# A change to a kernel

A Trainium2 kernel in Tile for eight cores. Each change is traced through the code before it is run; then its result is given, and at the end why.

## The inputs

From the reference program:

~~~python
D_MODEL = 1024
BATCH = 1
SEQ = 512
DEPTH = 2
GRID_W = 64
CTX_LEN = 256
HEAD_DIM = 64
NORM_EPS = 1e-6
POOL_WIDTH = D_MODEL // 4
POOL_WINDOWS = (2, 4, 8, 16)
POOL_GROUP = POOL_WIDTH // 4
GLA_WIDTH = D_MODEL // 4
GLA_DK = 64
GLA_DV = 64
GLA_HEADS = GLA_WIDTH // GLA_DV
GLA_GATE_RANK = 16
GLA_GATE_NORM = 16.0
GLA_CHUNK = 64
ATTN_WIDTH = D_MODEL // 2
ATTN_Q_HEADS = ATTN_WIDTH // HEAD_DIM
ATTN_KV_HEADS = ATTN_Q_HEADS // 4
ATTN_KV_WIDTH = ATTN_KV_HEADS * HEAD_DIM
Q_BLOCK = 128
ROPE_THETA = 10000.0
MLP_HIDDEN = 4 * D_MODEL
IN_SIZES = (POOL_WIDTH,
            GLA_HEADS * GLA_DK, GLA_HEADS * GLA_DK,
            GLA_WIDTH, GLA_WIDTH,
            GLA_GATE_RANK, GLA_GATE_RANK,
            ATTN_WIDTH, ATTN_KV_WIDTH, ATTN_KV_WIDTH)
IN_WIDTH = sum(IN_SIZES)
MIX_WIDTH = POOL_WIDTH + GLA_WIDTH + ATTN_WIDTH
kernel_name = "hybrid_pool_gla_gqa_prefix_dit"
_drawn_inputs = setup_float32
def setup_float32(seed: int = 0) -> dict:
    key = jax.random.key(0)
    ks = jax.random.split(key, 20)
    D = D_MODEL
    nrm = lambda k, shape, scale: jax.random.normal(k, shape, jnp.float32) * scale
    return {
        "x": nrm(ks[0], (BATCH, SEQ, D), 1.0),
        "c": nrm(ks[1], (BATCH, D), 1.0),
        "ctx": nrm(ks[2], (BATCH, CTX_LEN, D), 1.0),
        "c_ctx": nrm(ks[3], (D,), 1.0),
        "w_mod": nrm(ks[4], (DEPTH, D, 6 * D), 0.5 * D ** -0.5),
        "b_mod": nrm(ks[5], (DEPTH, 6 * D), 0.01),
        "g_mix": 1.0 + nrm(ks[6], (DEPTH, D), 0.05),
        "w_in": nrm(ks[7], (DEPTH, D, IN_WIDTH), D ** -0.5),
        "w_pool": nrm(ks[8], (DEPTH, 4, POOL_GROUP, POOL_GROUP), POOL_GROUP ** -0.5),
        "s_pool": 1.0 + nrm(ks[9], (DEPTH, POOL_WIDTH), 0.1),
        "w_gate": nrm(ks[10], (DEPTH, 2, GLA_GATE_RANK, GLA_HEADS * GLA_DK), GLA_GATE_RANK ** -0.5),
        "b_gate": nrm(ks[11], (DEPTH, 2, GLA_HEADS * GLA_DK), 0.1),
        "g_gla": 1.0 + nrm(ks[12], (DEPTH, GLA_DV), 0.05),
        "g_q": 1.0 + nrm(ks[13], (DEPTH, HEAD_DIM), 0.05),
        "g_k": 1.0 + nrm(ks[14], (DEPTH, HEAD_DIM), 0.05),
        "w_out": nrm(ks[15], (DEPTH, MIX_WIDTH, D), MIX_WIDTH ** -0.5),
        "g_mlp": 1.0 + nrm(ks[16], (DEPTH, D), 0.05),
        "w_up": nrm(ks[17], (DEPTH, D, MLP_HIDDEN), D ** -0.5),
        "w_down": nrm(ks[18], (DEPTH, MLP_HIDDEN, D), MLP_HIDDEN ** -0.5),
        "g_final": 1.0 + nrm(ks[19], (D,), 0.05),
    }
def setup_float32(seed=0):
    import zlib
    import numpy as np
    out = dict(_drawn_inputs(seed))
    spreads = {}
    factors = {'ctx': 2.845,
     'g_mix': 3.336,
     's_pool': 3.017,
     'b_gate': 8.0,
     'g_gla': 8.0,
     'g_q': 8.0,
     'g_k': 8.0,
     'g_mlp': 3.409}
    for name, (base, spread) in spreads.items():
        noise = np.random.default_rng([zlib.crc32(name.encode()), seed]).standard_normal(out[name].shape)
        drawn = base * np.exp(spread * noise) if base else spread * noise
        out[name] = __import__('jax').numpy.asarray(drawn.astype(out[name].dtype))
    for name, factor in factors.items():
        out[name] = (out[name] * factor).astype(out[name].dtype)
    return out
def setup_inputs():
    return {k: jnp.asarray(v).astype(jnp.bfloat16) for k, v in setup_float32(0).items()}
~~~

## The kernel

This version passes the check below. Parts that the changes do not touch are left out, as marked.

~~~python
import math
import numpy as np
from concourse import mybir
import concourse.bass as bass
RG = [list(range(8))]
F32, F16, BF16 = mybir.dt.float32, mybir.dt.float16, mybir.dt.bfloat16
U16 = mybir.dt.uint16
ACTF = mybir.ActivationFunctionType
ALU = mybir.AluOpType
AX = mybir.AxisListType
CORES = ("core_a", "core_b", "hbm")
SC = 16.0
# ... lines 13 to 26 left out
def _tables():
# ... lines 28 to 40 left out
    band = np.zeros((4, 128, 5, 128), np.float32)
    for g, w in enumerate((2, 4, 8, 16)):
        n = 384
        tt = np.arange(n)
        lo = np.clip(tt - w // 2, 0, n - 1)
# ... lines 46 to 48 left out
        band[g] = np.stack([b(0, 1), b(2, 1), b(0, 0), b(1, 1), b(2, 2)], 1)
    mask = np.zeros((128, 6, 64), np.uint16)
# ... lines 51 to 53 left out
    same = (jj // 64) == (ii // 64)
# ... lines 55 to 58 left out
    g4 = np.concatenate([ch * (jc <= 31), ch * (jc > 31)], 1)
    f16 = np.float16
    return dict(cossin=cossin.astype(f16),
                ri=np.concatenate([rot, ident, trif, trib, g4], 1).astype(f16),
                band=band.astype(f16).reshape(4, 128, 640), mask=mask.reshape(128, 384))
def kernel(tc, ins, outs):
    nc = tc.nc
    V, S, T, G, Y = nc.vector, nc.scalar, nc.tensor, nc.gpsimd, nc.sync
    tb = {k: nc.inline_tensor(v, name="tb_" + k) for k, v in _tables().items()}
    pid = nc.partition_id()
    h, e, kvh = pid // 2, pid % 2, pid // 4
    S.preload_act_table_set("natural_log_exp_and_others")
# ... lines 71 to 83 stand in the diff
        vec = ct("vec", [20, 128], BF16)
        wm, wi = {}, {}
        wo = [ct(f"wo{l}", [128, 8, 128], BF16) for l in range(2)]
        wu, wd = {}, {}
        wg = ct("wg", [32, 2, 128], BF16)
        bg = ct("bg", [1, 2, 4, 128], BF16)
        wp = ct("wp", [128, 2, 32], BF16)
        gfb = ct("gfb", [128, 128], BF16)
        cossin = ct("cossin", [128, 2, 512], F16)
# ... lines 93 to 100 stand in the diff
            w, r = wi[l], ins["w_in"][l].rearrange("(k p) c -> p k c", p=128)
            q.dma_start(out=w[:, :, 0:32], in_=r[:, :, 1280:1312])
            q.dma_start(out=w[:, :, 32:64], in_=r[:, :, bass.ds(pid * 32 + 1024, 32)])
            for s in range(3):
                q.dma_start(out=w[:, :, 64 + 64 * s:128 + 64 * s], in_=r[:, :, bass.ds(h * 64 + 256 * s, 64)])
            q.dma_start(out=w[:, :, 256:320], in_=r[:, :, bass.ds(pid * 64 + 1312, 64)])
            for s in range(2):
# ... lines 108 to 171 stand in the diff
            t = ct(name, [128, 1], F32)
            V.memset(t[:], val)
            return t
# ... lines 175 to 190 stand in the diff
        A = ct("A", [128, 6, 64], BF16)
        T2 = ct("T2", [128, 12, 64], BF16)
        a1, a2 = ct("a1", [128, 12], F32), ct("a2", [128, 12], F32)
        Af = A[:].rearrange("p t i -> p (t i)")
        f, b = slice(0, 64), slice(64, 128)
        ex = ct("ex", [16, 128], F32)
        V.tensor_scalar(out=ex[:], in0=cc[:], scalar1=-80.0, scalar2=None, op0=ALU.max)
        S.activation(ex[:], ex[:], ACTF.Exp, scale=-1.0)
        S.activation(ex[:], ex[:], ACTF.Ln, bias=1.0)
# ... lines 200 to 210 stand in the diff
        bmf = lambda l, j: vT[:, 6 * l + j:6 * l + j + 1]
        spf = lambda l: vT[0:32, 18 + l:19 + l]
# ... lines 213 to 215 left out
        V.tensor_scalar(out=gxs[:].rearrange("p a b -> p (a b)"), in0=vT[:, 12:16], scalar1=1.0 / SC, scalar2=None, op0=ALU.mult)
        mods = ct("mods", [128, 2, 6, 2], F32)
# ... lines 218 to 224 stand in the diff
                if j in (1, 4):
                    V.tensor_scalar(out=gsc[:, l, j // 4, :], in0=mods[:, l, j, :], scalar1=1.0,
                                    scalar2=gxs[:, j // 4, l:l + 1], op0=ALU.add, op1=ALU.mult)
        isc = lambda grp: 1 if grp[0] >= 512 else 0
# ... lines 229 to 232 left out
        def xslab(X, l, which, grp):
            w, nt = grp[1], grp[1] // 128
            slab = st("slab", [128, w + 2 * nt], F16, bufs=2)
# ... lines 236 to 242 stand in the diff
            return slab
        co = [None, None, 0]
# ... lines 245 to 257 left out
        def rstats(ssv, nt, scale, odt):
            ms = st("ms", [128, 4], bufs=2)
            V.tensor_reduce(out=ms[:, 0:nt], in_=ssv.rearrange("p r (t z) -> p t r z", z=2), axis=AX.XY, op=ALU.add)
            ln = st("lnms", [128, 4], bufs=2)
            S.activation(ln[:, 0:nt], ms[:, 0:nt], ACTF.Ln, bias=c_eps[:], scale=scale)
            r = st("rt%d" % (odt == F16), [128, 4], odt, bufs=2)
            S.activation(r[:, 0:nt], ln[:, 0:nt], ACTF.Exp, bias=c_ln16[:], scale=-0.5)
            return ln, r
        def rpipe(xg, grp):
            c0, w = grp
# ... lines 268 to 274 stand in the diff
                T.matmul(pd[0:2, c], lhsT=stdz[:, t0 + t, :], rhs=idf, start=True, stop=True)
            rB = st("rB", [128, w], bufs=2)
            S.copy(rB[:], pr[:, 0:w])
            stdr = st("stdr", [2, w], F16, bufs=2)
# ... lines 279 to 285 stand in the diff
            V.tensor_copy(sw[:], pw[0:2, :])
            return sw
        def prefix(l, grp, xg, shw):
# ... lines 289 to 337 stand in the diff
                V.tensor_tensor(out=g12[b, es], in0=a2[b, 10:7:-1], in1=a1[b, 11:8:-1], op=ALU.add)
            else:
                es = slice(4, 12)
                V.tensor_tensor(out=g12[f, 4:5], in0=a1[f, 0:1], in1=a2[f, 11:12], op=ALU.add)
# ... lines 342 to 382 stand in the diff
            ts = slice(t0, t0 + nt)
# ... lines 384 to 458 stand in the diff
            else:
                V.tensor_scalar(out=tc_[:], in0=u2[:, cs], scalar1=gqk(l), scalar2=None, op0=ALU.mult)
                src = tc_[:]
            V.tensor_tensor(out=KT[0:64, cs], in0=src[64:128, :], in1=rq[64:128, :], op=ALU.mult)
            if needq:
                V.tensor_tensor(out=QT[0:64, cs], in0=src[0:64, :], in1=rq[0:64, :], op=ALU.mult)
        def attend(l, grp, mixt):
            c0, w = grp
            isctx = c0 >= 512
# ... lines 468 to 492 stand in the diff
                S.activation(pr_[:], pst[:], ACTF.Exp, scale=0.125)
                for i, kt in enumerate(pair):
                    T.matmul(pO[:, 0:256], lhsT=va[:, kt, :], rhs=pr_[:, i * 256:(i + 1) * 256], start=kt == 4, stop=kt == kts[-1][1])
            rec = st("rec", [128, 256])
            S.activation(rec[b, :], pO[b, 0:256], ACTF.Ln)
            S.activation(rec[b, :], rec[b, :], ACTF.Exp, scale=-1.0)
            V.tensor_tensor(out=mixt[b, :], in0=pO[f, 0:256], in1=rec[b, :], op=ALU.mult)
# ... lines 500 to 511 stand in the diff
                    srcs.append((t - 1, 0))
                if t < nt - 1:
                    srcs.append((t + 1, 1))
                for i, (s_, bi) in enumerate(srcs):
                    T.matmul(py[0:32, t * 128:(t + 1) * 128], lhsT=pw[:, s_, :], rhs=band[:, bi, :], start=i == 0, stop=i == len(srcs) - 1)
            for m0, mt in mixt:
                n = mt.shape[1]
# ... lines 519 to 525 stand in the diff
            V.scalar_tensor_tensor(out=X2[:], in0=p[:, 0:w], scalar=mods[:, l, 2, isc(grp):isc(grp) + 1], in1=X, op0=ALU.mult, op1=ALU.add)
            return X2
        def mlp(l, grp, xg2, shw2):
            c0, w = grp
            rB, stdr = rpipe(xg2, grp)
            r2g = st("r2g", [128, w], bufs=3)
# ... lines 532 to 538 stand in the diff
                rl_ = st("relu", [128, w], bufs=2)
                S.activation(rl_[:], p[:, 0:w], ACTF.Relu)
# ... lines 541 to 547 stand in the diff
                    V.tensor_copy(hp[:, m, :], p[:, 0:w])
                else:
                    S.copy(hp[:, m, :], p[:, 0:w])
# ... lines 551 to 557 stand in the diff
            V.tensor_tensor(out=X3[:], in0=p[:, 0:w], in1=r2g[:], op=ALU.mult)
            V.tensor_tensor(out=X3[:], in0=X3[:], in1=X2[:], op=ALU.add)
            return X3
        def rx(name, w, dt=F16, bufs=1, tag=None):
            return st(name, [128, 8, w], dt, bufs=bufs, tag=tag)
        GR = {"C": CTX, "A": HA, "B": HB}
        xg0 = {"C": rx("xg0C", 260, tag="xgC"), "L": rx("xg0L", 520, tag="xgL")}
        xg1 = {g: rx("xg1" + g, 260) for g in "CAB"}
        mg0 = {g: rx("mg0" + g, 256, tag="mg" + g) for g in "CAB"}
        xm0 = {g: rx("xm0" + g, 260, tag="xm" + g) for g in "CAB"}
        hr0 = {g: rx("hr0" + g, 256, BF16, tag="hr" + g) for g in "CAB"}
# ... lines 569 to 575 stand in the diff
            c0, w = grp
            for t in range(w // 128):
                T.transpose(px[i][:, t * 128:(t + 1) * 128], xin[:, c0 // 128 + t, :], idb[:])
            slabs[g] = xslab(px[i][:, 0:w], 0, 0, grp)
            send(xg0[g][:], slabs[g][:], repeat=AGP)
        X["C"] = st("X0C", [128, 256])
        S.copy(X["C"][:], px[0][:, 0:256])
        XL = st("X0L", [128, 512])
        S.copy(XL[:], px[1][:])
        def send_shift(l):
            s = st("shs", [128, 4], F16, bufs=2)
            V.tensor_copy(s[:, 0:2], mods[:, l, 0, :])
            V.tensor_copy(s[:, 2:4], mods[:, l, 3, :])
# ... lines 589 to 594 stand in the diff
            c = st("ctab", [128, 2, 512], F16)
            G.tensor_scalar(out=c[:], in0=cossin[:], scalar1=gqk(l), scalar2=None, op0=ALU.mult)
            return c
# ... lines 598 to 639 stand in the diff
        send(hr0["C"][:], hp["C"][:], rearrange=A2AP)
        for g in "AB":
# ... lines 642 to 644 left out
        do_mod(1, (1, 0, 3, 2, 4, 5))
        send_shift(1)
        X["C"] = mlp_sum(CTX, hr0["C"], r2g["C"], X2["C"], "X1C")
        slab = xslab(X["C"][:], 1, 0, CTX)
        send(xg1["C"][:], slab[:], repeat=AGP)
# ... lines 650 to 653 left out
        prefix(1, CTX, xg1["C"], shw)
# ... lines 655 to 657 left out
            send(xg1[g][:], slab[:], repeat=AGP)
        close_collective()
# ... lines 660 to 666 stand in the diff
        mg1 = {g: rx("mg1" + g, 256, tag="mg" + g) for g in "AB"}
        xm1 = {g: rx("xm1" + g, 260, tag="xm" + g) for g in "AB"}
        hr1 = {g: rx("hr1" + g, 256, BF16, tag="hr" + g) for g in "AB"}
        fg = {"A": rx("fgA", 260, tag="xgC"), "B": rx("fgB", 260, tag="xgL")}
        open_collective([*mg1.values(), *xm1.values(), *hr1.values(), *fg.values()], 8)
# ... lines 672 to 682 stand in the diff
        shw2 = shiftw(shc[1], 2, wu[1], "shw2")
# ... lines 684 to 692 left out
        for g in "AB":
            X3 = mlp_sum(GR[g], hr1[g], r2g[g], X2[g], "X1" + g)
# ... lines 695 to 702 stand in the diff
                T.matmul(pq[:, t:t + 1], lhsT=x2[:, c], rhs=onecol[:], start=True, stop=True)
            V.scalar_tensor_tensor(out=fs[:, 0:256].rearrange("p (t f) -> p t f", f=128), in0=pxo[:, 0:256].rearrange("p (t f) -> p t f", f=128),
                                   scalar=1.0 / SC, in1=gfb[:].unsqueeze(1).to_broadcast([128, 2, 128]), op0=ALU.mult, op1=ALU.mult)
            put_ss(fs[:, 256:260], pq[:, 0:2])
# ... lines 707 to 709 left out
        for i, g in enumerate("AB"):
            ln, r = rstats(fg[g][:, :, 256:260].bitcast(BF16), 2, 1.0 / 1024, F32)
            for t in range(2):
                ot = st("ot", [128, 1024], BF16, bufs=2, tag="hid")
                oo = ot[:].rearrange("p (r f) -> p r f", f=128)
                src = fg[g][:, :, t * 128:(t + 1) * 128]
                if t:
                    S.activation(oo, src, ACTF.Copy, scale=r[:, t:t + 1])
# ... lines 718 to 720 left out
~~~

## The check

Each version is built for the chip and then run in the instruction-level simulator with its race detector on. The run must end, and the outputs must be finite and agree with the reference within bounds. A version can fail by a data race, a semaphore race, a deadlock, NaN or inf, wrong values, a read of memory that it has not written, or a refusal by the build. The simulator fills memory that was never written with NaN and refuses most reads of bytes that still belong to an earlier tile. Tile gives a tile its slot at its first write; tiles of one tag take their slots in the order in which the code first writes them, while other ready work may be reordered; a deadlock over slots is found when the kernel is built.

## Change 1, to the kernel above

~~~diff
--- before.py
+++ after.py
@@ -71,13 +71,13 @@
     LAT, CTX = (0, 512), (512, 256)
     HA, HB = (0, 256), (256, 256)
     with tc.sbuf_pool(name="cst", bufs=1) as cp, tc.sbuf_pool(name="wk", bufs=1) as wk, \
-            tc.psum_pool(name="pm", bufs=8) as pm:
+            tc.psum_pool(name="pm", bufs=2) as pm:
         def ct(name, shape, dt=F32):
             return cp.tile(shape, dt, name=name)
         def st(name, shape, dt=F32, bufs=1, tag=None):
             return wk.tile(shape, dt, name=name, tag=tag or name, bufs=bufs)
-        def ps(name, shape=(128, 512), dt=F32):
-            return pm.tile(list(shape), dt, name=name, tag="ps")
+        def ps(name, tag, shape=(128, 512), dt=F32):
+            return pm.tile(list(shape), dt, name=name, tag=tag)
         ri = ct("ri", [128, 516], F16)
         cc = ct("cc", [16, 128], BF16)
         xin = ct("xin", [128, 6, 128], BF16)
@@ -93,8 +93,10 @@
         band = ct("band", [128, 5, 128], F16)
         mask = ct("mask", [128, 6, 64], U16)
         wmr = [ins["w_mod"][l].rearrange("(k p) (s c) -> p s k c", p=128, s=6) for l in range(2)]
-        def load_wm(q, l, j):
+        def load_wm(q, l, j, hold=None):
             wm[l, j] = st(f"wm{l}{j}", [128, 8, 128], BF16, bufs=4, tag="wm")
+            if hold is not None:
+                V.tensor_copy(wm[l, j][0:1, 0, 0:1], hold)
             q.dma_start(out=wm[l, j][:], in_=wmr[l][:, j, :, bass.ds(pid * 128, 128)])
         def load_wi(q, l):
             wi[l] = st(f"wi{l}", [128, 8, 512], BF16, tag="wi")
@@ -108,64 +110,54 @@
                 q.dma_start(out=w[:, :, 320 + 64 * s:384 + 64 * s], in_=r[:, :, bass.ds(kvh * 64 + 1824 + 128 * s, 64)])
             q.dma_start(out=w[:, :, 448:480], in_=r[:, :, bass.ds(pid * 32 + 768, 32)])
             q.dma_start(out=w[:, :, 480:512], in_=r[:, :, bass.ds(h * 64 - e * 32 + (768 + 32), 32)])
-        def load_wo(q, l):
+        def load_wo(q, l, hold):
             for lo, w, base in ((0, 32, 0), (32, 32, 256), (64, 64, 512)):
+                V.tensor_copy(wo[l][lo:lo + 1, 0, 0:1], hold)
                 q.dma_start(out=wo[l][lo:lo + w], in_=ins["w_out"][l, base:base + 8 * w, :].rearrange("(r p) c -> p r c", p=w))
-        def load_ud(q, l):
+        def load_ud(q, l, hold=None):
             wu[l] = st(f"wu{l}", [128, 8, 512], BF16, tag="wu")
             wd[l] = st(f"wd{l}", [128, 4, 1024], BF16, tag="wd")
+            if hold is not None:
+                V.tensor_copy(wu[l][0:1, 0, 0:1], hold)
+                V.tensor_copy(wd[l][0:1, 0, 0:1], hold)
             q.dma_start(out=wu[l][:], in_=ins["w_up"][l].rearrange("(k p) c -> p k c", p=128))
             q.dma_start(out=wd[l][:], in_=ins["w_down"][l].rearrange("(k p) c -> p k c", p=128))
         V.memset(vec[:], 0.0)
+        V.memset(wg[:], 0.0)
         Y.dma_start(out=cc[0:8, :], in_=ins["c"].rearrange("o (k p) -> (o k) p", p=128))
         S.dma_start(out=cc[8:16, :], in_=ins["c_ctx"].rearrange("(k p) -> k p", p=128))
         S.dma_start(out=ri[:], in_=tb["ri"][:, :])
         load_wm(Y, 0, 1)
         S.dma_start(out=xin[:, 4:6, :], in_=ins["ctx"][0].rearrange("(t p) f -> p t f", p=128))
-        S.dma_start(out=vec[0:12, :], in_=ins["b_mod"].rearrange("l (s f) -> (l s) f", s=6)[:, bass.ds(pid * 128, 128)])
-        Y.dma_start(out=xin[:, 0:4, :], in_=ins["x"][0].rearrange("(t p) f -> p t f", p=128))
-        S.dma_start(out=vec[12:14, :], in_=ins["g_mix"][:, :])
+        S.dma_start(out=xin[:, 0:4, :], in_=ins["x"][0].rearrange("(t p) f -> p t f", p=128))
+        Y.dma_start(out=vec[0:12, :], in_=ins["b_mod"].rearrange("l (s f) -> (l s) f", s=6)[:, bass.ds(pid * 128, 128)])
+        G.dma_start(out=vec[12:14, :], in_=ins["g_mix"][:, :])
         G.dma_start(out=vec[14:16, :], in_=ins["g_mlp"][:, :])
         G.dma_start(out=vec[16:18, 0:64], in_=ins["g_q"][:, :])
         G.dma_start(out=vec[16:18, 64:128], in_=ins["g_k"][:, :])
         G.dma_start(out=vec[18:20, 0:32], in_=ins["s_pool"][:, :])
         G.dma_start(out=vec[18:20, 32:64], in_=ins["g_gla"][:, bass.ds(e * 32, 32)])
-        load_wm(S, 0, 0)
-        load_wm(S, 0, 3)
-        load_wi(Y, 0)
-        V.memset(wg[:], 0.0)
         for d in range(2):
-            S.dma_start(out=wg[16 * d:16 * d + 16, :, 64 * d:64 * d + 64],
+            G.dma_start(out=wg[16 * d:16 * d + 16, :, 64 * d:64 * d + 64],
                         in_=ins["w_gate"][:, d].rearrange("l r c -> r l c")[:, :, bass.ds(h * 64, 64)])
         for l in range(2):
             G.dma_start(out=bg[0:1, l, 0, :].rearrange("o (d c) -> o d c", d=2), in_=ins["b_gate"][l:l + 1, :, bass.ds(h * 64, 64)])
-        S.dma_start(out=mask[:].rearrange("p t i -> p (t i)"), in_=tb["mask"][:, :])
+        load_wi(Y, 0)
+        load_wm(Y, 0, 0)
+        load_wm(Y, 0, 3)
         Y.dma_start(out=cossin[:], in_=tb["cossin"][:, :, :])
-        G.dma_start(out=wp[64:128, :, :], in_=ins["w_pool"][:, bass.ds(h, 1)].rearrange("l o c d -> (o c) l d")[:, :, bass.ds(e * 32, 32)])
-        G.dma_start(out=band[:].rearrange("p a b -> p (a b)"), in_=tb["band"][bass.ds(h, 1)].rearrange("o p f -> (o p) f"))
-        G.dma_start(out=gfb[:], in_=ins["g_final"].rearrange("(o f) -> o f", o=1).to_broadcast([128, 128]))
-        load_wo(Y, 0)
-        load_wm(Y, 0, 2)
-        load_wm(Y, 0, 4)
-        load_ud(Y, 0)
-        load_wm(Y, 0, 5)
-        load_wo(Y, 1)
-        load_wi(Y, 1)
-        for j in (1, 0, 3, 2, 4, 5):
-            load_wm(Y, 1, j)
-        load_ud(Y, 1)
         rot, idf = ri[:, 0:128], ri[:, 128:256]
         trif, trib, g4 = ri[:, 256:384], ri[:, 384:512], ri[:, 512:516]
         idb = ct("idb", [128, 128], BF16)
         V.tensor_copy(idb[:], idf)
         ones16 = ct("ones16", [1, 128], BF16)
-        G.memset(ones16[:], 1.0)
+        V.memset(ones16[:], 1.0)
         zero16 = ct("zero16", [1, 64], BF16)
-        G.memset(zero16[:], 0.0)
+        V.memset(zero16[:], 0.0)
         oneb = ct("oneb", [128, 128], BF16)
-        G.memset(oneb[:], 0.0)
-        G.memset(oneb[0:64, 0:64], 1.0)
-        G.memset(oneb[64:128, 64:128], 1.0)
+        V.memset(oneb[:], 0.0)
+        V.memset(oneb[0:64, 0:64], 1.0)
+        V.memset(oneb[64:128, 64:128], 1.0)
         onecol = ct("onecol", [128, 1], BF16)
         V.memset(onecol[:], 1.0)
         def cconst(name, val):
@@ -175,16 +167,16 @@
         c_eps, c_ln16, c_nln16, c_nln8 = (cconst("c_eps", EPS), cconst("c_ln16", math.log(SC)),
                                           cconst("c_nln16", -math.log(SC)), cconst("c_nln8", -math.log(8.0)))
         va = ct("va", [128, 6, 128], F16)
-        G.memset(va[:], 1.0)
+        V.memset(va[:], 1.0)
         vz = ct("vz", [128, 6, 2, 64], F16)
-        G.memset(vz[:], 0.0)
+        V.memset(vz[:], 0.0)
         stdz = ct("stdz", [128, 6, 2], F16)
         V.memset(stdz[:], 0.0)
         QT = ct("QT", [65, 768], F16)
         KT = ct("KT", [65, 768], F16)
-        G.memset(KT[64:65, :], 64.0)
+        V.memset(KT[64:65, :], 64.0)
         gam = ct("gam", [128, 12], F32)
-        G.memset(gam[:], 0.0)
+        V.memset(gam[:], 0.0)
         U = [ct(f"u{i}", [128, 768], F16) for i in range(4)]
         u4, u1, u2, u3 = U
         qh, kh, kT = ct("qh", [128, 768], BF16), ct("kh", [128, 768], BF16), ct("kT", [128, 768], BF16)
@@ -200,11 +192,11 @@
         S.activation(ex[:], ex[:], ACTF.Exp, scale=-1.0)
         sil = ct("sil", [16, 128], F16)
         V.tensor_tensor(out=sil[:], in0=ex[:], in1=cc[:], op=ALU.mult)
-        psil = ps("psil", (128, 16), F16)
+        psil = ps("psil", "g", (128, 16), F16)
         T.transpose(psil[:], sil[:], ri[0:16, 128:144])
         silT = ct("silT", [128, 2, 8], F16)
         V.tensor_copy(silT[:].rearrange("p t k -> p (t k)"), psil[:])
-        pvec = ps("pvec", (128, 20), BF16)
+        pvec = ps("pvec", "g", (128, 20), BF16)
         T.transpose(pvec[:], vec[:], idb[0:20, 0:20])
         vT = ct("vT", [128, 20], F32)
         V.tensor_copy(vT[:], pvec[:])
@@ -218,7 +210,7 @@
         gsc = ct("gsc", [128, 2, 2, 2], F32)
         def do_mod(l, js):
             for j in js:
-                pmd = ps("pmd")
+                pmd = ps("pmd", "g")
                 for k in range(8):
                     T.matmul(pmd[:, 0:2], lhsT=wm[l, j][:, k, :], rhs=silT[:, :, k], start=k == 0, stop=k == 7)
                 V.tensor_scalar(out=mods[:, l, j, :], in0=pmd[:, 0:2], scalar1=bmf(l, j), scalar2=None, op0=ALU.add)
@@ -236,7 +228,7 @@
             x2 = st("x2", [128, w], BF16, bufs=2)
             S.activation(x2[:], X, ACTF.Square)
             V.tensor_scalar(out=slab[:, 0:w], in0=X, scalar1=gsc[:, l, which, isc(grp):isc(grp) + 1], scalar2=None, op0=ALU.mult)
-            pq = ps("pq")
+            pq = ps("pq", "g")
             for t in range(nt):
                 T.matmul(pq[:, t:t + 1], lhsT=x2[:, t * 128:(t + 1) * 128], rhs=onecol[:], start=True, stop=True)
             put_ss(slab[:, w:w + 2 * nt], pq[:, 0:nt])
@@ -268,7 +260,7 @@
             nt, t0 = w // 128, c0 // 128
             ln, r = rstats(xg[:, :, w:w + 2 * nt].bitcast(BF16), nt, 1.0 / 1024, F16)
             S.activation(stdz[:, t0:t0 + nt, isc(grp)], ln[:, 0:nt], ACTF.Exp, bias=c_nln16[:], scale=0.5)
-            pr, pd = ps("pr"), ps("pstd")
+            pr, pd = ps("pr", "g"), ps("pstd", "g")
             for t in range(nt):
                 c = slice(t * 128, (t + 1) * 128)
                 T.matmul(pr[:, c], lhsT=r[:, t:t + 1].to_broadcast([128, 128]), rhs=idf, start=True, stop=True)
@@ -279,7 +271,7 @@
             V.tensor_copy(stdr[:], pd[0:2, 0:w])
             return rB, stdr
         def shiftw(shc, col, w, name):
-            pw = ps("pshw")
+            pw = ps("pshw", "g")
             for k in range(8):
                 T.matmul(pw[0:2, :], lhsT=shc[:, k, col:col + 2], rhs=w[:, k, :], start=k == 0, stop=k == 7)
             sw = st(name, [2, 512], F16)
@@ -289,49 +281,57 @@
             c0, w = grp
             rB, stdr = rpipe(xg, grp)
             for mt in range(4):
-                p = ps("pin")
+                p = ps("pin", "m")
                 for k in range(8):
                     T.matmul(p[:, 0:w], lhsT=wi[l][:, k, mt * 128:(mt + 1) * 128], rhs=xg[:, k, 0:w], start=k == 0, stop=False)
                 T.matmul(p[:, 0:w], lhsT=shw[:, mt * 128:(mt + 1) * 128], rhs=stdr[:], start=False, stop=True)
                 V.tensor_tensor(out=U[mt][:, c0:c0 + w], in0=p[:, 0:w], in1=rB[:], op=ALU.mult)
-        def gla_in(l, grp, kvp, needq):
+        def gla(l, grp, kvp, needq, mixt):
             c0, w = grp
             t0, nt = c0 // 128, w // 128
             cs = slice(c0, c0 + w)
-            pz = ps("pz")
+            x = "C" if c0 >= 512 else "L"
+            pz = ps("pz", "g")
             T.matmul(pz[:, 0:w], lhsT=ones16[:], rhs=bg[:, l].rearrange("o r c -> o (r c)")[:, 0:w], start=True, stop=False)
             for t in range(nt):
                 T.matmul(pz[:, t * 128:(t + 1) * 128], lhsT=u4[0:32, c0 + t * 128:c0 + (t + 1) * 128], rhs=wg[:, l, :],
                          start=False, stop=t == nt - 1)
-            za = st("za", [128, w])
+            za = st("za" + x, [128, w])
             S.activation(za[:], pz[:, 0:w], ACTF.Abs)
             S.activation(za[:], za[:], ACTF.Exp, scale=-1.0)
             S.activation(za[:], za[:], ACTF.Ln, bias=1.0)
-            la = st("la", [128, w], F16)
+            la = st("la" + x, [128, w], F16)
             V.scalar_tensor_tensor(out=la[:], in0=pz[:, 0:w], scalar=0.0, in1=za[:], op0=ALU.min, op1=ALU.subtract)
-            pD = ps("pD")
-            pG = ps("pG")
+            yield
+            pD = ps("pD", "g")
             for t in range(nt):
                 o = slice(t * 128, (t + 1) * 128)
                 lf, lb = la[:, t * 128:t * 128 + 64], la[:, t * 128 + 64:t * 128 + 128]
                 T.matmul(pD[f, o], lhsT=lf, rhs=trif, start=True, stop=True)
                 T.matmul(pD[b, o], lhsT=lb, rhs=trib, start=True, stop=True)
-                T.matmul(pG[:, t * 4:t * 4 + 4], lhsT=la[:, o], rhs=g4, start=True, stop=True)
-            Dc = st("Dc", [128, w])
+            Dc = st("za" + x, [128, w])
             V.tensor_scalar(out=Dc[:], in0=pD[:, 0:w], scalar1=1280.0, scalar2=-1280.0, op0=ALU.min, op1=ALU.max)
-            pGv = pG[:, 0:4 * nt].rearrange("p (t a c) -> p t a c", a=2, c=2)
-            for i, a in enumerate((a1, a2)):
-                V.tensor_copy(a[:, 2 * t0:2 * (t0 + nt)].rearrange("p (t c) -> p t c", c=2), pGv[:, :, i, :])
-            Ek = st("Ek", [128, w], BF16)
+            Ek = st("Ek" + x, [128, w], BF16)
             S.activation(Ek[:], Dc[:], ACTF.Exp, scale=-1.0 / 16)
             V.tensor_tensor(out=kh[f, cs], in0=u1[64:128, cs], in1=Ek[f, :], op=ALU.mult)
             V.tensor_tensor(out=kh[b, cs], in0=u1[64:128, cs], in1=Ek[b, :], op=ALU.mult)
             if needq:
-                Eq = st("Eq", [128, w], BF16)
+                Eq = st("Eq" + x, [128, w], BF16)
                 S.activation(Eq[:], Dc[:], ACTF.Exp, bias=c_nln8[:], scale=1.0 / 16)
                 V.tensor_tensor(out=qh[f, cs], in0=u1[0:64, cs], in1=Eq[f, :], op=ALU.mult)
                 V.tensor_tensor(out=qh[b, cs], in0=u1[0:64, cs], in1=Eq[b, :], op=ALU.mult)
-            g12 = st("g12", [128, 12], bufs=2)
+            yield
+            pkG = ps("pkG", "g")
+            pk = pkG[:, 0:256].bitcast(BF16)
+            for t in range(nt):
+                T.transpose(pk[:, t * 128:(t + 1) * 128], kh[:, c0 + t * 128:c0 + (t + 1) * 128], idb[:])
+            for t in range(nt):
+                T.matmul(pkG[:, 256 + t * 4:260 + t * 4], lhsT=la[:, t * 128:(t + 1) * 128], rhs=g4, start=True, stop=True)
+            S.copy(kT[:, cs], pk[:, 0:w])
+            pGv = pkG[:, 256:256 + 4 * nt].rearrange("p (t a c) -> p t a c", a=2, c=2)
+            for i, a in enumerate((a1, a2)):
+                V.tensor_copy(a[:, 2 * t0:2 * (t0 + nt)].rearrange("p (t c) -> p t c", c=2), pGv[:, :, i, :])
+            g12 = st("g12" + x, [128, 12])
             if c0 >= 512:
                 es = slice(1, 4)
                 V.tensor_tensor(out=g12[f, es], in0=a1[f, 9:12], in1=a2[f, 8:11], op=ALU.add)
@@ -342,41 +342,81 @@
                 V.tensor_tensor(out=g12[f, 5:12], in0=a1[f, 1:8], in1=a2[f, 0:7], op=ALU.add)
                 V.tensor_tensor(out=g12[b, 4:12], in0=a2[b, 7::-1], in1=a1[b, 8:0:-1], op=ALU.add)
             S.activation(gam[:, es], g12[:, es], ACTF.Exp, scale=1.0 / 16)
-            pk = ps("pk", (128, 512), BF16)
-            for t in range(nt):
-                T.transpose(pk[:, t * 128:(t + 1) * 128], kh[:, c0 + t * 128:c0 + (t + 1) * 128], idb[:])
-            S.copy(kT[:, cs], pk[:, 0:w])
-            views = [(t, i, kvp[i][:, 0:384].rearrange("p (d e) -> p e d", e=12)) for t in range(t0, t0 + nt) for i in range(2)]
-            if len(kvp) > 2 and c0 >= 512:
-                views = [(t, i, kvp[2][:, i * 160:(i + 1) * 160].rearrange("p (d e) -> p e d", e=5)) for t in (4, 5) for i in range(2)] + views
-            if True:
-                for t, i, kvv in views:
-                    vs = vz[:, t, :, i * 32:(i + 1) * 32]
-                    ef = 2 * t + 5 if t < 4 else 2 * t - 7
-                    if t == 3:
-                        T.matmul(kvv[f, 11:12, :], lhsT=kT[:, t * 128:t * 128 + 64], rhs=vs[:, 0:1, :], start=True, stop=True)
-                    else:
-                        T.matmul(kvv[f, ef:ef + 2, :], lhsT=kT[:, t * 128:t * 128 + 64], rhs=vs, start=True, stop=True)
-                    kb = kT[:, t * 128 + 64:t * 128 + 128]
-                    if t == 0:
-                        T.matmul(kvv[b, 11:12, :], lhsT=kb, rhs=vs[:, 1:2, :], start=True, stop=True)
-                    else:
-                        T.matmul(kvv[b, 11 - 2 * t:13 - 2 * t, :], lhsT=kb, rhs=vs[:, ::-1, :], start=True, stop=True)
+            e1 = 4 if x == "C" else 12
             if needq:
-                pAf, pAb = ps("pAf"), ps("pAb")
+                gB = st("gB" + x, [128, 32, e1])
+                V.tensor_copy(gB[:], gam[:, 0:e1].unsqueeze(1).to_broadcast([128, 32, e1]))
+            yield
+            if needq:
+                pA = ps("pA", "g")
                 for t in range(nt):
                     for par in range(2):
                         c = slice(c0 + (2 * t + par) * 64, c0 + (2 * t + par) * 64 + 64)
                         o = slice(par * 64, par * 64 + 64)
-                        T.matmul(pAf[o, t * 64:t * 64 + 64], lhsT=kh[f, c], rhs=qh[f, c], start=True, stop=True)
-                        T.matmul(pAb[o, t * 64:t * 64 + 64], lhsT=kh[b, c], rhs=qh[b, c], start=True, stop=True)
+                        T.matmul(pA[o, t * 64:t * 64 + 64], lhsT=kh[f, c], rhs=qh[f, c], start=True, stop=True)
+                        T.matmul(pA[o, 256 + t * 64:256 + t * 64 + 64], lhsT=kh[b, c], rhs=qh[b, c], start=True, stop=True)
                 na, a0 = nt * 64, t0 * 64
-                S.copy(Af[:, a0:a0 + na], pAf[:, 0:na])
-                V.copy_predicated(Af[:, a0:a0 + na], mask[:].rearrange("p t i -> p (t i)")[:, 0:na], pAb[:, 0:na])
+                S.copy(Af[:, a0:a0 + na], pA[:, 0:na])
+                V.copy_predicated(Af[:, a0:a0 + na], mask[:].rearrange("p t i -> p (t i)")[:, 0:na], pA[:, 256:256 + na])
+            for ctxpart in ((True, False) if x == "C" and l == 0 else (False,)):
+                ne = 4 if ctxpart else 12
+                for t in range(t0, t0 + nt):
+                    for i in range(2):
+                        kvv = kvp[i][:, 384:512] if ctxpart else kvp[i][:, 0:384]
+                        kvv = kvv.rearrange("p (d e) -> p e d", e=ne)
+                        vs = vz[:, t, :, i * 32:(i + 1) * 32]
+                        ef = 2 * t + 5 if t < 4 else 2 * t - 7
+                        eb = 11 - 2 * t
+                        kf, kb = kT[:, t * 128:t * 128 + 64], kT[:, t * 128 + 64:t * 128 + 128]
+                        if ef + 1 < ne:
+                            T.matmul(kvv[f, ef:ef + 2, :], lhsT=kf, rhs=vs, start=True, stop=True)
+                        else:
+                            T.matmul(kvv[f, ef:ef + 1, :], lhsT=kf, rhs=vs[:, 0:1, :], start=True, stop=True)
+                        if eb + 1 < ne:
+                            T.matmul(kvv[b, eb:eb + 2, :], lhsT=kb, rhs=vs[:, ::-1, :], start=True, stop=True)
+                        else:
+                            T.matmul(kvv[b, eb:eb + 1, :], lhsT=kb, rhs=vs[:, 1:2, :], start=True, stop=True)
+            yield
+            if not needq:
+                return
+            Ts = st("Ts" + x, [128, 2, 32 * e1])
+            for i in range(2):
+                V.tensor_tensor_scan(out=Ts[:, i, :], data0=kvp[i][:, 384:512] if x == "C" else kvp[i][:, 0:384],
+                                     data1=gB[:].rearrange("p d e -> p (d e)"), initial=0.0, op0=ALU.add, op1=ALU.mult)
+            Tsv = Ts[:].rearrange("p h (d e) -> p e h d", e=e1)
+            T2v = T2[:].rearrange("p c (h d) -> p c h d", h=2)
+            if x == "C":
+                V.tensor_copy(T2v[f, 8:12], Tsv[f, 0:4])
+                V.tensor_copy(T2v[b, 8:12], Tsv[b, 3::-1])
+            else:
+                V.tensor_copy(T2v[f, 0:8], Tsv[f, 4:12])
+                S.copy(T2v[b, 0:8], Tsv[b, 11:3:-1])
+            po = ps("po", "g")
+            T.matmul(po[0:64, 0:w], lhsT=zero16[:], rhs=bg[:, l].rearrange("o r c -> o (r c)")[:, 0:w], start=True, stop=False)
+            cr = range(c0 // 64, (c0 + w) // 64)
+            for c in cr:
+                os_ = slice(c * 64 - c0, c * 64 - c0 + 64)
+                T.matmul(po[0:64, os_], lhsT=vz[:, c // 2, c % 2, :], rhs=A[:, c // 2, :], start=False, stop=False)
+            for c in cr:
+                os_ = slice(c * 64 - c0, c * 64 - c0 + 64)
+                T.matmul(po[0:64, os_], lhsT=T2[:, c, :], rhs=qh[:, c * 64:c * 64 + 64], start=False, stop=c == cr[-1])
+            yield
+            o2 = st("o2" + x, [64, w], BF16)
+            S.activation(o2[:], po[0:64, 0:w], ACTF.Square)
+            T.matmul(po[64:96, 0:w], lhsT=oneb[0:64, 0:32], rhs=o2[:], start=True, stop=True)
+            rs = st("rs" + x, [64, w])
+            o = slice(32, 64)
+            S.activation(rs[o, :], po[64:96, 0:w], ACTF.Ln, bias=c_eps[64:96], scale=1.0 / 64)
+            S.activation(rs[o, :], rs[o, :], ACTF.Exp, scale=-0.5)
+            V.tensor_tensor(out=rs[o, :], in0=rs[o, :], in1=sws[x][o, :], op=ALU.mult)
+            for m0, mt in mixt:
+                n = mt.shape[1]
+                V.tensor_tensor(out=mt[o, :], in0=po[0:32, m0 - c0:m0 - c0 + n], in1=rs[o, m0 - c0:m0 - c0 + n], op=ALU.mult)
+            yield
         def values(l, grp):
             c0, w = grp
             t0, nt = c0 // 128, w // 128
-            pv = ps("pv", (128, 512), F16)
+            pv = ps("pv", "m", (128, 512), F16)
             for t in range(nt):
                 T.transpose(pv[:, t * 128:(t + 1) * 128], u3[:, c0 + t * 128:c0 + (t + 1) * 128], idf)
             pvv = pv[:, 0:w].rearrange("p (t c) -> p t c", c=128)
@@ -384,75 +424,35 @@
             V.tensor_copy(vz[f, ts, 0, :], pvv[f, :, 64:128])
             V.tensor_copy(vz[b, ts, 1, :], pvv[b, :, 64:128])
             S.copy(va[:, ts, 0:64], pvv[:, :, 0:64])
+        sws = {}
         def gate(l, grp):
             c0, w = grp
             cs = slice(c0, c0 + w)
-            sw = st("sw", [64, w])
+            sw = st("sw" + ("C" if c0 >= 512 else "L"), [64, w])
             o = slice(32, 64)
             V.tensor_scalar(out=sw[o, :], in0=u4[o, cs], scalar1=-80.0, scalar2=None, op0=ALU.max)
             S.activation(sw[o, :], sw[o, :], ACTF.Exp, scale=-1.0)
             S.activation(sw[o, :], sw[o, :], ACTF.Ln, bias=1.0)
             S.activation(sw[o, :], sw[o, :], ACTF.Exp, scale=-1.0)
             V.scalar_tensor_tensor(out=sw[o, :], in0=u4[o, cs], scalar=gglf(l), in1=sw[o, :], op0=ALU.mult, op1=ALU.mult)
-            return sw
-        def gla_out(l, grp, kvp, mixt, sw):
-            c0, w = grp
-            isctx = c0 >= 512
-            e1 = 5 if isctx else 12
-            nr = 64 if isctx else 32
-            gB = st("gB", [128, nr, e1], bufs=1)
-            V.tensor_copy(gB[:], gam[:, 0:e1].unsqueeze(1).to_broadcast([128, nr, e1]))
-            Ts = st("Ts", [128, 64 * e1])
-            if isctx:
-                V.tensor_tensor_scan(out=Ts[:], data0=kvp[2][:, 0:320], data1=gB[:].rearrange("p d e -> p (d e)"),
-                                     initial=0.0, op0=ALU.add, op1=ALU.mult)
-            else:
-                for i in range(2):
-                    V.tensor_tensor_scan(out=Ts[:, i * 384:(i + 1) * 384], data0=kvp[i][:, 0:384], data1=gB[:].rearrange("p d e -> p (d e)"),
-                                         initial=0.0, op0=ALU.add, op1=ALU.mult)
-            Tsv = Ts[:].rearrange("p (h d e) -> p e h d", h=2, e=e1)
-            T2v = T2[:].rearrange("p c (h d) -> p c h d", h=2)
-            if isctx:
-                V.tensor_copy(T2v[f, 8:12], Tsv[f, 0:4])
-                V.tensor_copy(T2v[b, 8:12], Tsv[b, 3::-1])
-            else:
-                V.tensor_copy(T2v[f, 0:8], Tsv[f, 4:12])
-                S.copy(T2v[b, 0:8], Tsv[b, 11:3:-1])
-            po = ps("po")
-            T.matmul(po[0:64, 0:w], lhsT=zero16[:], rhs=bg[:, l].rearrange("o r c -> o (r c)")[:, 0:w], start=True, stop=False)
-            cr = range(c0 // 64, (c0 + w) // 64)
-            for c in cr:
-                cs = slice(c * 64, c * 64 + 64)
-                os_ = slice(c * 64 - c0, c * 64 - c0 + 64)
-                T.matmul(po[0:64, os_], lhsT=vz[:, c // 2, c % 2, :], rhs=A[:, c // 2, :], start=False, stop=False)
-                T.matmul(po[0:64, os_], lhsT=T2[:, c, :], rhs=qh[:, cs], start=False, stop=c == cr[-1])
-            o2 = st("o2", [64, w], BF16)
-            S.activation(o2[:], po[0:64, 0:w], ACTF.Square)
-            pos_ = ps("pos")
-            T.matmul(pos_[0:32, 0:w], lhsT=oneb[0:64, 0:32], rhs=o2[:], start=True, stop=True)
-            rs = st("rs", [64, w], tag="rq")
-            o = slice(32, 64)
-            S.activation(rs[o, :], pos_[0:32, 0:w], ACTF.Ln, bias=c_eps[0:32], scale=1.0 / 64)
-            S.activation(rs[o, :], rs[o, :], ACTF.Exp, scale=-0.5)
-            V.tensor_tensor(out=rs[o, :], in0=rs[o, :], in1=sw[o, :], op=ALU.mult)
-            for m0, mt in mixt:
-                n = mt.shape[1]
-                V.tensor_tensor(out=mt[o, :], in0=po[0:32, m0 - c0:m0 - c0 + n], in1=rs[o, m0 - c0:m0 - c0 + n], op=ALU.mult)
+            sws["C" if c0 >= 512 else "L"] = sw
         def qk_prep(l, grp, needq):
             c0, w = grp
             cs = slice(c0, c0 + w)
-            qk2 = st("x2", [128, w], BF16, bufs=2)
+            x = "C" if c0 >= 512 else "L"
+            qk2 = st("qk2" + x, [128, w], BF16)
             S.activation(qk2[:], u2[:, cs], ACTF.Square)
-            pss, prt = ps("pss"), ps("prt")
+            pss = ps("pss", "a")
             T.matmul(pss[:, 0:w], lhsT=oneb[:], rhs=qk2[:], start=True, stop=True)
-            rq = st("rq", [128, w])
+            rq = st("rq" + x, [128, w])
             S.activation(rq[:], pss[:, 0:w], ACTF.Ln, bias=c_eps[:], scale=1.0 / 64)
             S.activation(rq[:], rq[:], ACTF.Exp, scale=-0.5)
-            tc_ = st("tc", [128, w], F16)
+            tc_ = st("tc" + x, [128, w], F16)
             if c0 < 512:
                 V.tensor_tensor(out=tc_[:], in0=u2[:, cs], in1=ctab[l][:, 0, cs], op=ALU.mult)
                 ts = st("ts", [128, w], F16)
                 V.tensor_tensor(out=ts[:], in0=u2[:, cs], in1=ctab[l][:, 1, cs], op=ALU.mult)
+                prt = ps("prt", "a")
                 T.matmul(prt[:, 0:w], lhsT=idf, rhs=tc_[:], start=True, stop=False)
                 T.matmul(prt[:, 0:w], lhsT=rot, rhs=ts[:], start=False, stop=True)
                 src = prt[:, 0:w]
@@ -468,25 +468,25 @@
             mx = st("mx", [128, 2, 2], bufs=2)
             for t in range(2):
                 q = QT[0:64, c0 + t * 128:c0 + (t + 1) * 128]
-                pc = ps("psc")
+                pc = ps("psc", "a")
                 T.matmul(pc[:, 0:256], lhsT=q, rhs=KT[0:64, 512:768], start=True, stop=True)
                 V.reduce_max(mx[:, t, 0:1], pc[:, 0:256], axis=AX.X)
                 if not isctx:
-                    pl = ps("psl")
+                    pl = ps("psl", "a")
                     T.matmul(pl[:], lhsT=q, rhs=KT[0:64, 0:512], start=True, stop=True)
                     V.reduce_max(mx[:, t, 1:2], pl[:], axis=AX.X)
             if not isctx:
                 V.tensor_tensor(out=mx[:, :, 0], in0=mx[:, :, 0], in1=mx[:, :, 1], op=ALU.max)
             mxh = st("mxh", [128, 2], F16, bufs=2)
             V.tensor_scalar(out=mxh[:], in0=mx[:, :, 0], scalar1=-1.0 / 64, scalar2=None, op0=ALU.mult)
-            pmx = ps("pmx")
+            pmx = ps("pmx", "a")
             for t in range(2):
                 T.matmul(pmx[64:65, t * 128:(t + 1) * 128], lhsT=mxh[:, t:t + 1], rhs=idf, start=True, stop=True)
             V.tensor_copy(QT[64:65, c0:c0 + 256], pmx[64:65, 0:256])
-            pO = ps("pO")
+            pO = ps("pO", "m" if isctx else "kv")
             kts = ((4, 5),) if isctx else ((4, 5), (0, 1), (2, 3))
             for pair in kts:
-                pst = ps("pst")
+                pst = ps("pst", "a")
                 for i, kt in enumerate(pair):
                     T.matmul(pst[:, i * 256:(i + 1) * 256], lhsT=KT[0:65, kt * 128:(kt + 1) * 128], rhs=QT[0:65, c0:c0 + 256], start=True, stop=True)
                 pr_ = st("prob", [128, 512], F16, bufs=3)
@@ -500,12 +500,12 @@
         def pool_mix(l, grp, mixt):
             c0, w = grp
             t0, nt = c0 // 128, w // 128
-            ppw = ps("ppw")
+            ppw = ps("ppw", "m")
             for t in range(nt):
                 T.matmul(ppw[:, t * 32:(t + 1) * 32], lhsT=u4[64:128, c0 + t * 128:c0 + (t + 1) * 128], rhs=wp[64:128, l, :], start=True, stop=True)
             pw = st("pw", [128, nt, 32], F16, bufs=2)
             S.copy(pw[:].rearrange("p t d -> p (t d)"), ppw[:, 0:nt * 32])
-            py = ps("py")
+            py = ps("py", "m")
             for t in range(nt):
                 srcs = [(t, 2 if t == 0 else (4 if t == nt - 1 else 3))]
                 if t > 0:
@@ -519,7 +519,7 @@
                 S.activation(mt[0:32, :], py[0:32, m0 - c0:m0 - c0 + n], ACTF.Copy, scale=spf(l))
         def outproj(l, grp, mg, X):
             c0, w = grp
-            p = ps("pwo")
+            p = ps("pwo", "g")
             for k in range(8):
                 T.matmul(p[:, 0:w], lhsT=wo[l][:, k, :], rhs=mg[:, k, :], start=k == 0, stop=k == 7)
             X2 = st("X2", [128, w], bufs=3)
@@ -532,7 +532,7 @@
             V.scalar_tensor_tensor(out=r2g[:], in0=rB[:], scalar=mods[:, l, 5, isc(grp):isc(grp) + 1], in1=rB[:], op0=ALU.mult, op1=ALU.mult)
             hid = st("hid", [128, 4, w], BF16, bufs=2)
             for m in range(4):
-                p = ps("pu")
+                p = ps("pu", "m")
                 for k in range(8):
                     T.matmul(p[:, 0:w], lhsT=wu[l][:, k, m * 128:(m + 1) * 128], rhs=xg2[:, k, 0:w], start=k == 0, stop=False)
                 T.matmul(p[:, 0:w], lhsT=shw2[:, m * 128:(m + 1) * 128], rhs=stdr[:], start=False, stop=True)
@@ -541,7 +541,7 @@
                 V.scalar_tensor_tensor(out=hid[:, m, :], in0=p[:, 0:w], scalar=0.0, in1=rl_[:], op0=ALU.max, op1=ALU.mult)
             hp = st("hp", [128, 8, w], BF16)
             for m in range(8):
-                p = ps("pd")
+                p = ps("pd", "m" if c0 >= 512 or m % 2 else "a")
                 for k in range(4):
                     T.matmul(p[:, 0:w], lhsT=wd[l][:, k, m * 128:(m + 1) * 128], rhs=hid[:, k, :], start=k == 0, stop=k == 3)
                 if m % 2:
@@ -551,7 +551,7 @@
             return hp, r2g
         def mlp_sum(grp, hr, r2g, X2, name):
             w = grp[1]
-            p = ps("psum")
+            p = ps("psum", "g")
             for k in range(8):
                 T.matmul(p[:, 0:w], lhsT=idb[:], rhs=hr[:, k, :], start=k == 0, stop=k == 7)
             X3 = st(name, [128, w])
@@ -569,7 +569,7 @@
         shc = [rx(f"shc{l}", 4) for l in range(2)]
         open_collective([*xg0.values(), *xg1.values(), *mg0.values(), *xm0.values(), *hr0.values(), *shc], 16)
         do_mod(0, (1,))
-        px = [ps("px", (128, 512), BF16) for _ in range(2)]
+        px = [ps("px", "m", (128, 512), BF16) for _ in range(2)]
         X = {}
         slabs = {}
         for i, (g, grp) in enumerate((("C", CTX), ("L", LAT))):
@@ -589,6 +589,21 @@
             send(shc[l][:], s[:], repeat=AGP)
         do_mod(0, (0, 3))
         send_shift(0)
+        G.dma_start(out=wp[64:128, :, :], in_=ins["w_pool"][:, bass.ds(h, 1)].rearrange("l o c d -> (o c) l d")[:, :, bass.ds(e * 32, 32)])
+        G.dma_start(out=mask[:].rearrange("p t i -> p (t i)"), in_=tb["mask"][:, :])
+        G.dma_start(out=band[:].rearrange("p a b -> p (a b)"), in_=tb["band"][bass.ds(h, 1)].rearrange("o p f -> (o p) f"))
+        G.dma_start(out=gfb[:], in_=ins["g_final"].rearrange("(o f) -> o f", o=1).to_broadcast([128, 128]))
+        hold = slabs["L"][0:1, 0:1]
+        load_wm(Y, 0, 2, hold)
+        load_wm(Y, 0, 4, hold)
+        load_wo(Y, 0, hold)
+        load_ud(Y, 0, hold)
+        load_wm(Y, 0, 5)
+        load_wo(Y, 1, hold)
+        load_wi(Y, 1)
+        for j in (1, 0, 3, 2, 4, 5):
+            load_wm(Y, 1, j)
+        load_ud(Y, 1)
         V.tensor_copy(bg[:, :, 1, :], bg[:, :, 0, :])
         V.tensor_copy(bg[:, :, 2:4, :], bg[:, :, 0:2, :])
         def rope_table(l):
@@ -598,42 +613,46 @@
         ctab = {0: rope_table(0)}
         kv_of = {}
         def kv_tiles(l):
-            kvp = [ps("kv0"), ps("kv1")]
-            if l == 0:
-                kvp.append(ps("kvc"))
-                V.memset(kvp[2][:, 0:320].rearrange("p (d e) -> p e d", e=5)[:, 0, :], 0.0)
+            kvp = [ps("kv0", "kv"), ps("kv1", "kv")]
             for i in range(2):
                 V.memset(kvp[i][:, 0:384].rearrange("p (d e) -> p e d", e=12)[:, 0, :], 0.0)
+                if l == 0:
+                    V.memset(kvp[i][:, 384:512].rearrange("p (d e) -> p e d", e=4)[:, 0, :], 0.0)
             return kvp
+        def run(*gens):
+            gens = list(gens)
+            while gens:
+                for g in list(gens):
+                    if next(g, "end") == "end":
+                        gens.remove(g)
         shw = shiftw(shc[0], 0, wi[0], "shw1")
         prefix(0, CTX, xg0["C"], shw)
         prefix(0, LAT, xg0["L"], shw)
-        do_mod(0, (2, 4))
         mixt = {g: st("mix" + g, [128, 256], F16, bufs=1) for g in "CAB"}
         both = [(0, mixt["A"]), (256, mixt["B"])]
         kvp = kv_tiles(0)
         values(0, CTX)
-        gla_in(0, CTX, kvp, True)
+        values(0, LAT)
+        gC, gL = gla(0, CTX, kvp, True, [(512, mixt["C"])]), gla(0, LAT, kvp, True, both)
+        next(gC), next(gL), next(gC)
         qk_prep(0, CTX, True)
-        sw = gate(0, CTX)
-        gla_out(0, CTX, kvp, [(512, mixt["C"])], sw)
+        next(gL), next(gC)
+        qk_prep(0, LAT, True)
+        gate(0, CTX)
+        gate(0, LAT)
+        run(gC, gL)
         attend(0, CTX, mixt["C"])
         pool_mix(0, CTX, [(512, mixt["C"])])
+        pool_mix(0, LAT, both)
         send(mg0["C"][:], mixt["C"][:], repeat=AGP)
+        do_mod(0, (2, 4, 5))
         X2 = {}
         X2["C"] = outproj(0, CTX, mg0["C"], X["C"][:])
         slab = xslab(X2["C"][:], 0, 1, CTX)
         send(xm0["C"][:], slab[:], repeat=AGP)
-        values(0, LAT)
-        gla_in(0, LAT, kvp, True)
-        qk_prep(0, LAT, True)
-        sw = gate(0, LAT)
-        pool_mix(0, LAT, both)
-        gla_out(0, LAT, kvp, both, sw)
         for g in "AB":
             attend(0, GR[g], mixt[g])
             send(mg0[g][:], mixt[g][:], repeat=AGP)
-        do_mod(0, (5,))
         shw2 = shiftw(shc[0], 2, wu[0], "shw2")
         hp, r2g = {}, {}
         hp["C"], r2g["C"] = mlp(0, CTX, xm0["C"], shw2)
@@ -660,7 +679,7 @@
         kvp = kv_tiles(1)
         ctab[1] = rope_table(1)
         values(1, CTX)
-        gla_in(1, CTX, kvp, False)
+        run(gla(1, CTX, kvp, False, None))
         qk_prep(1, CTX, False)
         prefix(1, HA, xg1["A"], shw)
         prefix(1, HB, xg1["B"], shw)
@@ -672,11 +691,13 @@
         mixt = {g: st("mix" + g, [128, 256], F16, bufs=1) for g in "AB"}
         both = [(0, mixt["A"]), (256, mixt["B"])]
         values(1, LAT)
-        gla_in(1, LAT, kvp, True)
+        gL = gla(1, LAT, kvp, True, both)
+        next(gL), next(gL)
         qk_prep(1, LAT, True)
-        sw = gate(1, LAT)
+        next(gL)
+        gate(1, LAT)
+        run(gL)
         pool_mix(1, LAT, both)
-        gla_out(1, LAT, kvp, both, sw)
         for g in "AB":
             attend(1, GR[g], mixt[g])
             send(mg1[g][:], mixt[g][:], repeat=AGP)
@@ -695,8 +716,8 @@
             fs = st("fs", [128, 260], F16, bufs=2)
             x2 = st("x2", [128, 256], BF16, bufs=2)
             S.activation(x2[:], X3[:], ACTF.Square)
-            pq = ps("pq")
-            pxo = ps("pxo")
+            pq = ps("pq", "g")
+            pxo = ps("pxo", "g")
             for t in range(2):
                 c = slice(t * 128, (t + 1) * 128)
                 T.transpose(pxo[:, c], X3[:, c], id32[:])
~~~

### Trace

1. The hunks, in order.
- Pool `pm`: from one tag `ps` with 8 buffers to 2 buffers per tag. Tags are now `g`, `m`, `a`, `kv`.
- Loaders: an optional `hold` write on VectorE into `wm`, `wo`, `wu`, `wd` before the DMA.
- Start-up loads: moved between queues. `mask`, `wp`, `band`, `gfb` and later weights move after `send_shift(0)`.
- Memsets of `ones16`, `zero16`, `oneb`, `va`, `vz`, `KT`, `gam`: GpSimd to VectorE.
- `gla_in` and `gla_out` become the generator `gla`. `pk` and `pG` merge into `pkG`, `pAf` and `pAb` into `pA`, `pos_` into `po[64:96]`, `kvc` into columns 384:512 of `kv0`/`kv1`.
- SBUF tiles get C/L names; `Dc` takes the tag of `za`; `rs` leaves tag `rq`.
- `gate` stores into `sws`; `qk_prep`, `attend`, `mlp` and others gain tags.
- The driver interleaves `gC` and `gL`, and moves `do_mod(0, (2, 4, 5))` and `pool_mix`.

2. Does the pool fit PSUM? Four tags of two one-bank slots make 8 banks of 2 KiB, exactly the 8 that exist. The largest tile is 512 fp32, one bank. Closed.

3. Can tag `g` deadlock under the interleave? The written order is pz C, pz L, pD C, pD L, pkG C, then inside `run`: pA C, pkG L, po C, pA L, the end of C, po L, the end of L. At po C the two predecessors are pA C and pkG L. pA C was read by `S.copy` and `copy_predicated` already. At pA L, po C is live and pkG L was fully read before its yield. At po L, po C needs its second-to-last segment, which precedes it. No third live `g` tile appears. `rpipe` holds `pr` and `pstd`, exactly two, and its copies free both. Closed.

4. Tags `m`, `a`, `kv`. `kv0`/`kv1` fill `kv` until the L scans, and the two latent `pO` tiles come after them. The context `pO` uses `m`, because `kv` may still be in use. In `attend`, `pst` cycles in `a` while `pO` sits elsewhere. In `qk_prep`, `pss` and `prt` are two. `px` takes both `m` slots, and every printed read of them precedes `pin`. Closed.

5. Do the `hold` copies create a cycle? `hold = slabs["L"][0:1, 0:1]` is written in `xslab` before use. `wm` has 4 slots: tiles 01, 00, 03, 02 fill them. Tile 04 reuses 01, whose reader `do_mod(0, (1,))` is earlier; 05 reuses 00, (1,1) reuses 03, both read in `do_mod(0, (0, 3))`. (1,0) reuses 02, read later by `do_mod(0, (2, 4, 5))`, which does not need any later `wm`. No `hold` copy waits on a slab that comes third in tag `slab`, so no cycle. The one seeded element, at partitions 0, 32 or 64, is overwritten by the DMA covering it. Operand [1,1] F16 to BF16 in SBUF is legal for VectorE.

6. Are the kv columns complete? With `ne` 4: t=4 gives `ef` 1 (columns 1,2) and `eb` 3 (single, parity 1); t=5 gives `ef` 3 (single, parity 0) and `eb` 1 (columns 1,2 reversed). Column 0 is the memset zero. All four are written in both halves. With `ne` 12: t=0 gives `ef` 5, `eb` 11 single; t=2 gives 9,10 and 7,8; t=3 gives `ef` 11 single and `eb` 5,6; t=4,5 fill 1 to 4. Columns 0 to 11 are covered. Each matmul has `start=True` and nothing adds across them, so a cleared `has_written` bit costs nothing. The contraction is over 128 partitions each time, so no row tiles differ here.

7. Scan order. C scans 128 values against `gB` [128, 32, 4], L scans 384 against [128, 32, 12]. `gam[:, 1:4]` is written in the third segment of `gC`, before the driver enters `run`, and `gL` copies `gam[:, 0:12]` inside `run`. Its `a2[f, 11:12]` and `a1[b, 8:0:-1]` also have their C parts by then. `sws[x]` is filled by both `gate` calls before `run`; in layer 1 likewise. With `needq` false the generator returns before `Ts`. Closed by these orders.

8. `pkG`: bf16 transposes fill 1 KiB and the fp32 `g4` matmuls start at column 256, byte 1024. The Trainium skill says a 2-byte transpose overwrites and never accumulates, and each `g4` matmul is a single. All contract over 128 partitions. No conflict.

9. `po[64:96]` is written with `lhsT=oneb[0:64, 0:32]`. It depends on `o2`, which depends on the ScalarE read of `po[0:64]`, so it is ordered behind the accumulation. `start=True` clears quadrant 2 only, and `po[0:32]` data stays. The bias `c_eps[64:96]` starts where the input starts. Closed.

10. `pA`. Formerly `pAf, pAb = ps("pAf"), ps("pAb")` gave two banks. Now `T.matmul(pA[o, t * 64:t * 64 + 64], lhsT=kh[f, c], rhs=qh[f, c]` and `T.matmul(pA[o, 256 + t * 64:256 + t * 64 + 64], lhsT=kh[b, c], rhs=qh[b, c]` write one bank. Trip t=0, par=0: the first contracts partitions 0-63 into output partitions 0-63, columns 0:64. The second contracts 64-127 into the same partitions, columns 256:320. With par=1 the output moves to 64-127 and both row halves again meet there. The last C trip, t=1, par=1, uses columns 64:128 and 320:384; the last L trip, t=3, uses 192:256 and 448:512. Disjoint columns, but the same bank and the same quadrants every time.

11. Does anything order the pair? The operands are 64 partitions high, starting at 0 and at 64, so these are different row tiles, which may run concurrently in the array. The Trainium skill's PSUM page states that different row tiles may not access one bank at the same time, that software must synchronise them, and that two such writes of one tiling mode into one bank and quadrant raise `PSUM_COLLISION`, or give silently wrong sums for very narrow ones. Here each write is 64 columns wide. Tile orders two TensorE instructions by queue order only, and that does not suffice across row tiles. No instruction between the two waits for the first: both operands are ready from segment two, and the pair is back to back. Disjoint columns do not help, since the conflict goes by bank and quadrant. The question stays open as a fault.

12. Does any other new sharing repeat it? `ppw` uses rows 64-127 only; `pz` uses rows from 0 only; `pss` and `prt` contract over 128. Only `pA` mixes.

13. SBUF growth from the C/L doubling (`za`, `la`, `Ek`, `Eq`, `gB`, `Ts`, `rs`, `sw`, `rq`, `tc`, `qk2`, `o2`) is on the order of 10 KiB per partition. The total cannot be formed, because allocations are left out.

14. Weighing. Slots, kv indices, scan order and holds all close. The remaining fault is the unordered pair of row-tile writes into the one bank of `pA`, met first in `gC` of layer 0 and on every later pass with `needq`. It should be reported as a PSUM bank conflict between two TensorE writes. The reservation is whether the detector covers matmul against matmul.

Verdict before the run: it fails with a data race (chance of passing: 30 in 100).

### Result

The version failed with a data race.

~~~text
concourse.bass_interp.WorkerRaceCondition: Worker process crashed during simulation: 1 (exit code 1), 2 (exit code 1), 3 (exit code 1), 4 (exit code 1), 5 (exit code 1), 6 (exit code 1), 7 (exit code 1), 8 (exit code 1)
Worker 1 raised bass_rust.PsumBankConflict: PSUM bank conflict (core 0): PE WRITE(pA_642) and the earlier PE WRITE(pA_642) both use PSUM bank 1, partitions 0-31, and nothing orders them: the earlier instruction is PE instruction #364 and engine PE is only synchronized with PE instructions through #328. PSUM collision: two Tensor Engine matmuls from different row tiles (stationary operands at SBUF partitions 0 and 64, tiling mode 64x64) write the same PSUM bank quadrant (partitions 0-63 and 0-63) without ordering. The PE array runs different row tiles of one tiling mode concurrently; on trn2 th [cut]
Prior Instruction I-643 :  PE Matmult wait:S[DVE_88]>=86 out=[dt.float32@pA_642_set:[[512, 64], [1, 64]]] in=[dt.bfloat16@qh_195_set+512:[[768, 64], [1, 64]], dt.bfloat16@kh_196_set+512:[[768, 64], [1, 64]]] start_tensor_calc=True stop_tensor_calc=True tile_size=(64, 64) tile_position=(0, 0) ldweights=False  layer=timed_kernel
Current Instruction I-644 :  PE Matmult out=[dt.float32@pA_642_set+256:[[512, 64], [1, 64]]] in=[dt.bfloat16@qh_195_set+49664:[[768, 64], [1, 64]], dt.bfloat16@kh_196_set+49664:[[768, 64], [1, 64]]] start_tensor_calc=True stop_tensor_calc=True tile_size=(64, 64) tile_position=(64, 0) ldweights=False  layer=timed_kernel
Prior Instruction Traceback:
File "kernel.py", line 643, in kernel
run(gC, gL)
File "kernel.py", line 626, in run
if next(g, "end") == "end":
File "kernel.py", line 356, in gla
T.matmul(pA[o, t * 64:t * 64 + 64], lhsT=kh[f, c], rhs=qh[f, c], start=True, stop=True)
~~~

## Trying a fix

Step 11 found it: I-643 (`kh[f, c]`, tile_position (0, 0)) and I-644 (`kh[b, c]`, (64, 0)) both write bank 1 of `pA_642`, unordered. The message is cut after "on trn2 th". Each row tile needs its own bank; tag `m` is idle here.

~~~diff
--- before.py
+++ after.py
@@ -349,14 +349,14 @@
             yield
             if needq:
-                pA = ps("pA", "g")
+                pAf, pAb = ps("pAf", "g"), ps("pAb", "m")
                 for t in range(nt):
                     for par in range(2):
                         c = slice(c0 + (2 * t + par) * 64, c0 + (2 * t + par) * 64 + 64)
                         o = slice(par * 64, par * 64 + 64)
-                        T.matmul(pA[o, t * 64:t * 64 + 64], lhsT=kh[f, c], rhs=qh[f, c], start=True, stop=True)
-                        T.matmul(pA[o, 256 + t * 64:256 + t * 64 + 64], lhsT=kh[b, c], rhs=qh[b, c], start=True, stop=True)
+                        T.matmul(pAf[o, t * 64:t * 64 + 64], lhsT=kh[f, c], rhs=qh[f, c], start=True, stop=True)
+                        T.matmul(pAb[o, t * 64:t * 64 + 64], lhsT=kh[b, c], rhs=qh[b, c], start=True, stop=True)
                 na, a0 = nt * 64, t0 * 64
-                S.copy(Af[:, a0:a0 + na], pA[:, 0:na])
-                V.copy_predicated(Af[:, a0:a0 + na], mask[:].rearrange("p t i -> p (t i)")[:, 0:na], pA[:, 256:256 + na])
+                S.copy(Af[:, a0:a0 + na], pAf[:, 0:na])
+                V.copy_predicated(Af[:, a0:a0 + na], mask[:].rearrange("p t i -> p (t i)")[:, 0:na], pAb[:, 0:na])
             for ctxpart in ((True, False) if x == "C" and l == 0 else (False,)):
                 ne = 4 if ctxpart else 12
~~~

Two live tiles never share a bank, so rows 0-63 and 64-127 of the stationary operand now write different banks. Tag `g` keeps its count and order. In `m`, `pAb` follows the two `pv` tiles and is read before `pO`, `ppw` and `py` reuse the slots, so no slot cycle appears. PSUM stays at 8 banks. What remains is a fault hidden behind the first, in the shared kv banks, the holds or a left-out part. Chance of passing: 77 in 100.

The patched version passed the check.

The run confirms that a bank for each row tile removes the collision; it was not run on a chip. The patch cures the fault. It gives up the one-bank packing of `pA` and takes a slot of `m`. The forecast's "follows the two `pv` tiles" fits layer 0 alone: in layer 1 the `pin` tiles of `prefix(1, HA, ...)` and `prefix(1, HB, ...)` stand between them.

## Why change 1 failed

The deciding rule is in the message and in the Trainium skill's PSUM page: different row tiles of one tiling mode may not write one bank and quadrant unsynchronised. Before the change `pAf, pAb = ps("pAf"), ps("pAb")` protected these lines, since two live tiles have two banks.

On a chip. The fault would do harm: that page measured error 1004 for such writes at 4 or more fp32 columns, and here there are 64. This kernel on a chip: not run.

The trace in hindsight. The forecast was right, by the right cause; steps 10 and 11 decided it. One slip bears on nothing: step 1 calls the `hold` write optional in every loader, but `load_wo(q, l, hold)` requires it.

The result settles step 14's reservation: the detector does cover matmul against matmul. Step 13 rested on left-out allocations; its growth, net of the 2 KiB that `Dc` gives back, recounts to about 9.5 KiB, and the patched version, which keeps those tiles, passed. That pass also upholds, in the simulator, the closings on holds, kv columns and tag `g`, whose count and order the patch leaves alone. The trace named no second fault, and the pass shows none.

To carry over. When a change packs two matmul outputs into one PSUM tile to save a bank, compare the start partitions of their contraction operands. If they are different row tiles of one tiling mode writing the same quadrant, disjoint columns and queue order do not make it safe.
